# A change to a kernel

A Trainium2 kernel in raw Bass. Each change is traced through the code before it is run; then its result is given, and at the end why.

## The inputs

From the reference program:

~~~python
D_MODEL = 1024
BATCH = 1
SEQ = 256
DEPTH = 1
D_MIX = D_MODEL
D_LRU = D_MIX // 2
D_ATTN = D_MIX - D_LRU
N_LRU_BLOCKS = 8
LRU_BLOCK = D_LRU // N_LRU_BLOCKS
CONV_WIDTH = 4
LRU_C = 8.0
N_HEADS = 8
HEAD_DIM = D_ATTN // N_HEADS
MOBA_BLOCK = 256
MOBA_TOPK = 3
Q_CHUNK = 32
REL_BUCKETS = 32
REL_MAX_DIST = 128
N_GROUPS = 4
EXPERTS_PER_GROUP = 8
N_EXPERTS = N_GROUPS * EXPERTS_PER_GROUP
EXPERT_TOPK = 2
D_EXPERT = 256
MOE_ROWS = 128
LN_EPS = 1e-5
DEEPNORM_ALPHA = (2.0 * DEPTH) ** 0.25
DEEPNORM_BETA = (8.0 * DEPTH) ** -0.25
N_MOD = 6
D_IN_PROJ = 2 * D_LRU + 3 * D_ATTN
DEPTH_2 = 4
N_MIXERS = 3
N_SUB = 3
NORM_EPS = 1e-6
D_FF = 2816
MACARON_W = 0.5
N_A = (DEPTH_2 + 2) // 3
N_B = (DEPTH_2 + 1) // 3
N_C = DEPTH_2 // 3
N_A_VRES = max(N_A - 1, 0)
RW_HEAD = 64
RW_HEADS = D_MODEL // RW_HEAD
RW_DECAY_LORA = max(32, int(round(1.8 * D_MODEL ** 0.5 / 32)) * 32)
RW_AAA_LORA = max(32, int(round(1.8 * D_MODEL ** 0.5 / 32)) * 32)
RW_GN_EPS = 64e-5
MB_GROUPS = 8
def setup_inputs(seed=0):
    out = dict(first_inputs(seed))
    for name, value in second_inputs(seed + 1).items():
        if name != "x":
            out[name + "_2"] = value
    return out
def setup_inputs(seed=0):
    import zlib
    import numpy as np
    out = dict(_drawn_inputs(seed))
    spreads = {}
    factors = {'b_ada': 3.141,
     'conv_b': 7.651,
     'w_gate_a': 2.778,
     'b_gate_a': 8.0,
     'b_gate_x': 8.0,
     'norm_lru_g': 8.0,
     'norm_attn_g': 8.0,
     'b_router_group': 8.0,
     'b_router_expert': 26.595,
     'rw_w1_2': 8.0,
     'rw_w2_2': 8.0,
     'rw_a0_2': 6.151,
     'rw_k_k_2': 3.685,
     'rw_k_a_2': 3.339,
     'rw_ln_w_2': 5.434,
     'rw_ln_b_2': 8.0,
     'rw_v0_2': 64.0,
     'rw_v1_2': 21.52,
     'mb_conv_b_2': 7.457,
     'mb_D_2': 3.614,
     'mb_norm_g_2': 4.056,
     'sw_q_norm_2': 8.0,
     'sw_k_norm_2': 8.0,
     'sw_sinks_2': 64.0,
     'rw_v2_2': 8.0}
    for name, (base, spread) in spreads.items():
        noise = np.random.default_rng([zlib.crc32(name.encode()), seed]).standard_normal(out[name].shape)
        drawn = base * np.exp(spread * noise) if base else spread * noise
        out[name] = jnp.asarray(drawn.astype(out[name].dtype))
    for name, factor in factors.items():
        out[name] = (out[name] * factor).astype(out[name].dtype)
    return out
~~~

## The kernel

This version passes the check below. Parts that the changes do not touch are left out, as marked.

~~~python
from contextlib import ExitStack
import numpy as np
import concourse.bass as bass
from concourse import mybir
P = 128
SEQ = 256
D = 1024
KC = D // P
D_LRU, D_ATTN = 512, 512
HEADS_A, HEAD = 8, 64
REL_BUCKETS, REL_MAX_DIST = 32, 128
N_GROUPS, PER_GROUP = 4, 8
# ... lines 13 to 25 left out
SLOTS, UNIT = 4, 6144
LEVELS = 6
HALF = P // 2
# ... lines 29 to 111 left out
    rows, at = [], 0
# ... lines 113 to 179 left out
    place, at = {}, 0
# ... lines 181 to 188 left out
        at, n = place[name]
# ... lines 190 to 214 left out
    at, n = place["router_b"]
# ... lines 216 to 222 left out
    place, at = {}, 0
# ... lines 224 to 227 left out
def const_array():
# ... lines 229 to 231 left out
        at, n = place[name]
# ... lines 233 to 237 left out
    row, col = i[:, None] % HALF, np.arange(HALF)[None, :]
# ... lines 239 to 268 left out
        self.sem = nc.semaphore(name).__enter__()
        self.before = 0
        self.made = 0
    def count(self, n):
        self.made += n
        return n
    def at(self, k):
        return self.before + k
class Core:
# ... lines 278 to 284 left out
        at = nc.sbuf_base
        self.ring = sb("ring", [P, SLOTS, UNIT])
        self.ring_split = [nc.alloc_sbuf_tensor_at(f"ring_split{q}", [P, UNIT], mybir.dt.float32r, offset=at + 4 * UNIT * q)
                           for q in range(SLOTS)]
        at = nc.sbuf_base
        self.bufs = sb("bufs", [P, 10, 2048])
# ... lines 291 to 295 left out
        at = nc.sbuf_base
        self.w_spare = nc.alloc_sbuf_tensor("w_spare", [P, D], mybir.dt.float32r)
        self.spare = nc.alloc_sbuf_tensor_at("spare", [P, D], F32, offset=at)
        self.consts = sb("consts_sb", [P, const_plan()[0]["band"][0]])
        self.cols = sb("cols_sb", [P, column_plan()[1]])
        self.mod = sb("mod", [P, 9 * KC])
        self.mod_sums = sb("mod_sums", [P, 9 * KC])
# ... lines 303 to 324 left out
        at, n = const_plan()[0][name]
        return self.consts[:, at:at + n]
    def load_const(self, sync, name, dst):
        at, n = const_plan()[0][name]
# ... lines 329 to 331 left out
    def col(self, name):
        at, n = column_plan()[0][name]
        return self.cols[:, at:at + n]
    def event(self, name):
        if name not in self.names:
            self.names[name] = Event(self.nc, name)
        return self.names[name]
# ... lines 339 to 360 left out
        unit, at, n, _ = self.place[key]
# ... lines 362 to 379 left out
def weight_high(core, act, b, key, slots, done):
# ... lines 381 to 383 left out
    unit, at, n, _ = core.place[key]
# ... lines 385 to 387 left out
    act.activation(slots[b % len(slots)], core.ring[:, unit % SLOTS, at:at + n], ACT.Copy).then_inc(high.sem, high.count(1))
# ... lines 389 to 392 left out
    unit, at, n, _ = core.place[key]
# ... lines 394 to 396 left out
def weight_parts(core, b, key, slots, kcs=KC):
    unit, at, n, _ = core.place[key]
# ... lines 399 to 404 left out
def project_split(core, pe, b, key, slots, x, out, done, kcs=KC):
# ... lines 406 to 412 left out
def project_first_pair(core, pe, keys, slots, x, bank, arrived, done, kcs=KC, per=1):
# ... lines 414 to 445 left out
def ada_quarter(core, dve, q, slot, c_row, into):
    done = core.event("ada_step")
    w = slot[:, q * D:(q + 1) * D]
    dve.tensor_tensor_reduce(w, w, c_row, 1.0, 0.0, ALU.mult, ALU.add, into).then_inc(done.sem, 1)
FIRST_HALVES, SECOND_HALVES = 4, 4
def first_ada_stage(core, x_in, cent, squares):
    slots = [core.bufs[:, 4 + 2 * q:6 + 2 * q, :].rearrange("p b n -> p (b n)") for q in range(3)] + [core.ring[:, 2, 0:4 * D]]
    c_row = core.bufs[:, 3, D:2 * D]
# ... lines 454 to 457 left out
    with core.nc.Block() as block:
# ... lines 459 to 461 left out
        c_loaded, silu_ready, step = core.event("c_loaded"), core.event("c_silu"), core.event("ada_step")
# ... lines 463 to 466 left out
        def _(sync):
            sync.dma_start(core.x[:], x_in.rearrange("(c p) t -> p c t", p=P)).then_inc(x_loaded.sem, x_loaded.count(16))
            sync.dma_start(core.consts[:], core.consts_dram[:, 0:const_plan()[0]["band"][0]]).then_inc(consts_loaded.sem, consts_loaded.count(16))
            sync.dma_start(c_row, core.c_rows[0:1, :].to_broadcast([P, D])).then_inc(c_loaded.sem, c_loaded.count(16))
# ... lines 471 to 474 left out
            for k in range(FIRST_HALVES):
                sync.dma_start(slots[k], core.ada[k, :, :]).then_inc(loaded[k].sem, loaded[k].count(16))
# ... lines 477 to 483 left out
        def _(act):
            act.wait_ge(c_loaded.sem, c_loaded.at(16))
            act.activation(c_row, c_row, ACT.Silu).then_inc(silu_ready.sem, silu_ready.count(1))
# ... lines 487 to 519 left out
        def _(dve):
            def quarters(k):
# ... lines 522 to 535 left out
            dve.wait_ge(step.sem, step.at(4 * FIRST_HALVES))
# ... lines 537 to 539 left out
            link(dve.tensor_tensor(core.mod[:, 0:n], core.mod_sums[:, 0:n], core.col("b_ada")[:, 0:n], ALU.add))
# ... lines 541 to 544 left out
def pair_sums(core, pool, squares, squared, paired, per=1, offset=0, pairs=KC // 2):
# ... lines 546 to 549 left out
def token_sums(core, pe, rows, bank, arrived, summed, n=KC, per=1, first=0):
# ... lines 551 to 567 left out
def spread_tokens(core, pe, column, bank, spread, at=0):
# ... lines 569 to 575 left out
        at = t * heads + 2 * c
# ... lines 577 to 585 left out
def root_of_tokens(core, act, turn=0, n=2):
# ... lines 587 to 589 left out
def inverse_root_of_tokens(core, dve, bank, count, eps, turn=0, n=2):
# ... lines 591 to 600 left out
    def __init__(self, core, kind, squares, bank, eps=NORM_EPS, turn=0):
        self.core, self.kind, self.squares, self.bank, self.eps, self.turn = core, kind, squares, bank, eps, turn
# ... lines 603 to 608 left out
        core = self.core
# ... lines 610 to 649 left out
def center_stage(core, cent, squares, gain, shift, dst, pre=None, then=None):
# ... lines 651 to 653 left out
        after = NextNorm(core, then, squares, 6, turn=1) if then else None
# ... lines 655 to 719 left out
def glu_stage(core, key, n, src, residual, ada=None, shift=None, early=0, pre=None, then=None, next_key=None, ahead=None):
# ... lines 721 to 727 left out
    after = NextNorm(core, then, core.buf(6), 0) if then else None
    next_early = 2 if next_key else 0
    with nc.Block() as block:
# ... lines 731 to 734 left out
        step, ada_loaded = core.event("ada_step"), [core.event(f"ada_loaded{q}") for q in range(4)]
        c_loaded, c_ready = core.event("c_loaded"), core.event("c_silu")
        layer, range0, ranges = ada or (0, 0, 0)
        half0 = 2 * (6 + 9 * layer + range0)
        ada_slot = core.bufs[:, 6:8, :].rearrange("p b n -> p (b n)")
        c_row = core.bufs[:, 9, 0:D]
# ... lines 741 to 765 left out
        def _(sync):
            if ranges:
                sync.dma_start(c_row, core.c_rows[1:2, :].to_broadcast([P, D])).then_inc(c_loaded.sem, c_loaded.count(16))
            core.load_ahead(sync, (key, n - 1))
        @block.tensor
        def _(pe):
# ... lines 772 to 775 left out
            def up_products(j, at, ada_half=None):
                if j >= 2:
                    pe.wait_ge(h_ready.sem, h_ready.at(at - 1))
                for b in range(4):
                    number, slot = up_piece(at, b), (b + 1) % 3
# ... lines 781 to 802 left out
            def down_products(j, at, last_unit=False):
                pe.wait_ge(h_low.sem, h_low.at(at))
                for f in range(2):
                    slot = (f + 1) % 3 if last_unit else (f + 2) % 3
# ... lines 807 to 829 left out
        def _(act):
            def high_part(j, b, number, slot):
# ... lines 832 to 835 left out
                nc.scalar.activation(w_split[:, slot, 0, :], piece(j, b), ACT.Copy).then_inc(high.sem, 1)
            def loaded(j, at):
                act.wait_ge(core.loaded[(unit0 + j) % SLOTS].sem, 16 * ((unit0 + j) // SLOTS + 1) + (at - j) * (16 // SLOTS))
            def silu(j, at):
                act.wait_ge(piece_used.sem, piece_used.at(at * 6 - 4) if j else piece_used.at(4))
                nc.scalar.activation(silu_a[j % 2], half(j, 0), ACT.Silu).then_inc(act_done.sem, 1)
            def h_high_part(j, at):
# ... lines 843 to 845 left out
                nc.scalar.activation(h_split[:, j % 2, 0, :, :], h_full, ACT.Copy).then_inc(h_high.sem, 1)
# ... lines 847 to 858 left out
            def load_half(k):
                act.wait_ge(step.sem, step.at(k * 4))
                for q in range(4):
                    act.dma_start(ada_slot[:, q * D:(q + 1) * D],
                                  core.ada[bass.ds(k + half0, 1), :, q * D:(q + 1) * D].rearrange("a p n -> p (a n)"))\
                        .then_inc(ada_loaded[q].sem, 16)
# ... lines 865 to 867 left out
            for c in range(KC):
                if shift is not None:
                    apply_shift(core, act, u_split[:, 0, :, :], src, shift, c, u_high)
                else:
                    act.activation(u_split[:, 0, c, :], src[:, c, :], ACT.Copy).then_inc(u_high.sem, u_high.count(1))
# ... lines 873 to 875 left out
            if ranges:
                act.wait_ge(c_loaded.sem, c_loaded.at(16))
                act.activation(c_row, c_row, ACT.Silu).then_inc(c_ready.sem, c_ready.count(1))
# ... lines 879 to 891 left out
            if ahead:
                act.wait_ge(h_low.sem, h_low.at(n))
                for key, slot in zip(*ahead):
                    unit, at, size, _ = core.place[key]
                    act.wait_ge(core.loaded[unit % SLOTS].sem, 16 * (unit // SLOTS + 1))
                    act.activation(slot, core.ring[:, unit % SLOTS, at:at + size], ACT.Copy).then_inc(high.sem, 1)
# ... lines 898 to 910 left out
        def _(dve):
# ... lines 912 to 925 left out
            def sum_quarter(column, k, q):
                dve.wait_ge(ada_loaded[q].sem, ada_loaded[q].at(k * 16 + 16))
                ada_quarter(core, dve, q, ada_slot, c_row, column)
# ... lines 929 to 934 left out
            def keep_turn(turn):
                dve.wait_ge(step.sem, step.at(turn * 16 + (16 + 4 * odd)))
                dve.tensor_copy(core.mod_sums[:, bass.ds(turn * 16 + (column0 + 4 * odd), 16)], core.mod_part[:])\
                    .then_inc(kept.sem, 1)
            def unit(j, at, ada_half):
                def ada(q):
                    if ada_half is not None:
                        column = edge_column(ada_half, q) if isinstance(ada_half, int) else part_column(j, q)
                        sum_quarter(column, ada_half, q)
# ... lines 944 to 950 left out
                ada(0)
                ada(1)
                low_part(j - 1, 5, down_piece(at, 1), 0)
                freed(down_piece(at, 1) + 1)
                ada(2)
                ada(3)
# ... lines 957 to 976 left out
            if ranges:
                dve.wait_ge(c_ready.sem, c_ready.at(1))
# ... lines 979 to 990 left out
            def ahead_low(b):
                key, slot = ahead[0][b], ahead[1][b]
                unit, at, size, _ = core.place[key]
                dve.wait_ge(high.sem, high.at(6 * n + b + 1))
                nc.vector.tensor_tensor(core.ring_split[unit % SLOTS][:, at:at + size], core.ring[:, unit % SLOTS, at:at + size],
                                        slot.bitcast(F32), ALU.subtract).then_inc(low.sem, 1)
            link = chain(core, dve, "dve")
            if pre:
                dve.wait_ge(step.sem, step.at(8 * ranges))
# ... lines 1000 to 1022 left out
            step.made += 8 * ranges
            core.freed.made += n
    core.end_stage()
    core.split_early = len(ahead[0]) if ahead else 0
# ... lines 1027 to 1036 left out
def first_projection_stage(core, rows, shift, raw, xc, y_act, qk, v_tok):
# ... lines 1038 to 1041 left out
    with core.nc.Block() as block:
        projected, raw_copied, u_high, u_low, convolved, summed = (
# ... lines 1044 to 1051 stand in the diff
        def v_piece(p, low=False):
            unit, at, n, _ = core.place[("w_v", p)]
# ... lines 1054 to 1064 stand in the diff
            sync.wait_ge(u_low.sem, u_low.at(KC))
            core.load_ahead(sync, ("gate_x", 0))
# ... lines 1067 to 1082 left out
        def _(act):
            def evacuate(g):
                act.wait_ge(projected.sem, projected.at(2 * g + 2))
                if g == 2:
                    act.wait_ge(rows_stored.sem, rows_stored.made)
                if g < 4:
# ... lines 1089 to 1095 stand in the diff
            for b in range(3, 16):
# ... lines 1097 to 1111 stand in the diff
            w = core.col("conv_w")
            n = 4 * FIRST_HALVES
            def convolve(g):
# ... lines 1115 to 1117 left out
                for k in range(4):
                    for c in (2 * g, 2 * g + 1):
                        tap, column = raw_rows[:, c, k:k + SEQ], w[:, 4 * k + c:4 * k + c + 1]
                        if k == 0:
                            last = dve.tensor_scalar(xc[:, c, :], tap, column, core.col("conv_b")[:, c:c + 1], ALU.mult, ALU.add)
                        else:
                            last = dve.scalar_tensor_tensor(xc[:, c, :], tap, column, xc[:, c, :], ALU.mult, ALU.add)
# ... lines 1125 to 1135 stand in the diff
                if c in (2, 4, 6):
                    weight_low(core, dve, c // 2 - 1, keys[c // 2 - 1], slots)
                if c:
                    split_low(core, dve, u[1], rows, u[0], shift, c - 1, u_high, u_low)
            split_low(core, dve, u[1], rows, u[0], shift, KC - 1, u_high, u_low)
            for b in range(3, 16):
# ... lines 1142 to 1160 stand in the diff
    neg, pos, e, t, z, sp, c8, nc8 = (s[:, 4 * k:4 * k + 4] for k in range(8))
    with core.nc.Block() as block:
# ... lines 1163 to 1181 left out
        def _(act):
            act.wait_ge(small_in.sem, small_in.at(1))
            act.activation(e, neg, ACT.Exp).then_inc(small_exp.sem, small_exp.count(1))
            for g, (dst, bias) in enumerate(((r, "b_gate_a"), (i, "b_gate_x"))):
                act.wait_ge(gate_sums.sem, gate_sums.at(g + 1))
                for c in range(4):
                    act.activation(dst[:, c, :], bank(g)[:, c, :], ACT.Sigmoid, bias=core.col(bias)[:, c:c + 1])\
# ... lines 1189 to 1217 left out
def attention_stage(core, heads, q, k, v, bias, out, s_buf, p_buf, pt_buf, sinks=None):
# ... lines 1219 to 1222 left out
    with core.nc.Block() as block:
# ... lines 1224 to 1285 left out
        def _(act):
            def exps(h):
# ... lines 1288 to 1290 left out
                for t in range(2):
                    if sinks is not None:
                        act.activation(stat(h, 3)[:, t:t + 1], sinks[:, h:h + 1], ACT.Exp, bias=stat(h, 1)[:, t:t + 1])
                    e = act.activation(p_buf(h)[:, t, :], s_buf(h)[:, t, :], ACT.Exp, bias=stat(h, 1)[:, t:t + 1],
                                       accum_out=stat(h, 2)[:, t:t + 1])
                e.then_inc(exped.sem, exped.count(1))
            def turned_copy(h):
# ... lines 1298 to 1300 left out
                act.activation(pt_buf(h), bank(1, h), ACT.Copy).then_inc(turned_sb.sem, turned_sb.count(1))
            def head_out(h):
                act.wait_ge(attended.sem, attended.at(h + 1))
                base = HEAD * (h % 2)
                act.activation(out(h), bank(2, h)[base:base + HEAD, 0, :], ACT.Copy).then_inc(stored.sem, stored.count(1))
# ... lines 1306 to 1314 left out
    core.end_stage()
def first_output_stage(core, merged, residual, pre, c_row):
# ... lines 1317 to 1323 stand in the diff
        @block.sync
        def _(sync):
            for k in range(count):
                if k >= 2:
                    sync.wait_ge(step.sem, step.at(4 * (k - 1)))
                sync.dma_start(slots[k % 2], core.ada[first + k, :, :]).then_inc(ada_loaded[k % 2].sem, ada_loaded[k % 2].count(16))
# ... lines 1330 to 1336 left out
        def _(dve):
            link = chain(core, dve, "dve")
            pre(dve, link)
            for k in range(count):
                dve.wait_ge(ada_loaded[k % 2].sem, ada_loaded[k % 2].at(16 * (k // 2 + 1)))
                for q in range(4):
                    at = 4 * (first + k) + q
# ... lines 1344 to 1350 stand in the diff
                residual(dve, y, c).then_inc(after.ready.sem, after.ready.count(1))
            after.on_vector(dve)
    core.end_stage()
def output_stage(core, key, n, rows, high, low, slots, residual, pre, next_key=None):
    y = core.psum[:, 0:4, :].rearrange("p b (c t) -> p (b c) t", t=SEQ)
    after = NextNorm(core, "root", core.buf(9), 4)
# ... lines 1357 to 1360 left out
    with core.nc.Block() as block:
# ... lines 1362 to 1374 left out
        def _(act):
            for c in range(0, n, 2):
                act.activation(high[:, c:c + 2, :], rows[:, c:c + 2, :], ACT.Copy).then_inc(u_high.sem, u_high.count(1))
# ... lines 1378 to 1383 left out
            for b in range(next_early):
                act.activation(w_split[:, b, 0, :], piece(b), ACT.Copy).then_inc(w_high.sem, 1)
# ... lines 1386 to 1410 left out
def moe_stage(core, u, residual, gate):
# ... lines 1412 to 1418 left out
    at = 2 * n
# ... lines 1420 to 1432 left out
    over, group = tile(1, G), tile(1, 1)
    slot_gates = tile(WINDOWS, E)
    bc = lambda a, w: a.to_broadcast([P, 2, w])
    u_tok = core.bufs[:, 1, :].rearrange("p (t n) -> p t n", t=2)
    u_win = [core.bufs_split[:, b, :].rearrange("p (h n) -> p h n", h=2) for b in (2, 0)]
    w_high = [core.bufs_split[:, 3 + q // 2, (q % 2) * D:(q % 2 + 1) * D] for q in range(4)]
    places = core.bufs[:, 5, 0:WINDOWS * SEQ].rearrange("p (w t n) -> p w t n", w=WINDOWS, t=2)
    places_t = core.bufs[:, 5, WINDOWS * SEQ:(WINDOWS + 1) * SEQ]
    ada_slot = core.bufs[:, 6:8, :].rearrange("p b n -> p (b n)")
    silu_a = [core.bufs[:, 8, q * SEQ:(q + 1) * SEQ] for q in range(2)]
    hidden = [core.bufs[:, 8, (2 + q) * SEQ:(3 + q) * SEQ] for q in range(2)]
    h_split = core.bufs_split[:, 8, 4 * SEQ:8 * SEQ].rearrange("p (j h n) -> p j h n", j=2, h=2)
    c_row = core.bufs[:, 9, 0:D]
    y_out = core.bufs[:, 9, D:2 * D]
    scaled_y = core.state[:].rearrange("p a n -> p (a n)")
    up = lambda j: core.psum[:, j % 2, :]
    turned = lambda j: core.psum[:, 2 + (j + 1) % 2, 0:SEQ]
    little = core.psum[:, 2, :]
# ... lines 1451 to 1457 stand in the diff
        return 6 * j + 8 + f if j < units - 1 else 6 * units - 2 + f
    def up_ends(j):
# ... lines 1460 to 1466 left out
    def ada_quarters(step):
        return [q for q in (step - first_quarter,) if 0 <= q < quarters]
    with nc.Block() as block:
        routed, softened, soft_in, chosen, ranked, placed, weighted, slot_gated, index_ready = (core.event(x) for x in (
            "routed", "softened", "soft_in", "gate_ready", "gate_turned", "gate_sb", "mixed", "evacuated", "gate_stored"))
# ... lines 1472 to 1474 left out
        u_high, u_low, high, low, piece_used, act_done, h_ready, h_turned, h_high, h_low = (core.event(x) for x in (
# ... lines 1476 to 1485 stand in the diff
            core.group_base = sync.value_load(core.group_index[0:1, 0:1], min_val=0, max_val=G - 1) * E + core.rows[unit0]
            core.load_ahead(sync, ("moe", units - 1))
        @block.tensor
        def _(pe):
# ... lines 1490 to 1563 left out
            for t in range(2):
                pe.matmul(core.psum[:, 0, t * n:(t + 1) * n], ones[0:1, :], core.col("router_b")[0:1, :],
# ... lines 1566 to 1613 left out
        def _(act):
            def high_part(j, b, number):
                if number >= 4:
                    act.wait_ge(piece_used.sem, piece_used.at(number - 3))
                act.activation(w_high[number % 4], piece(j, b), ACT.Copy).then_inc(high.sem, high.count(1))
            def silu(j):
                act.wait_ge(piece_used.sem, piece_used.at(up_ends(j)))
                act.activation(silu_a[j % 2], up(j)[:, 0:D_EXPERT], ACT.Silu).then_inc(act_done.sem, act_done.count(1))
            def hidden_high(j):
# ... lines 1623 to 1625 left out
                act.activation(h_split[:, j % 2, 0, :], turned(j), ACT.Copy).then_inc(h_high.sem, h_high.count(1))
            def window_high(w):
                if w >= 2:
                    act.wait_ge(piece_used.sem, piece_used.at(up_ends(E * (w - 1) - 1)))
                for b in range(2):
                    act.wait_ge(gathered.sem, gathered.at(2 * w + b + 1))
                    act.activation(u_win[w % 2][:, 0, b * 512:(b + 1) * 512], core.psum[:, 6 + b, :], ACT.Copy)\
                        .then_inc(u_high.sem, u_high.count(1))
            def copy_tokens(t):
                act.wait_ge(u_turned.sem, u_turned.at(t + 1))
                for b in range(2):
                    act.activation(u_tok[:, t, b * 512:(b + 1) * 512], core.psum[:, 4 + 2 * t + b, :], ACT.Copy)\
                        .then_inc(tok_copied.sem, tok_copied.count(1))
            def copy_y(w):
# ... lines 1640 to 1642 left out
                for half in range(2):
                    act.activation(y_out[:, half * 512:(half + 1) * 512], y[:, half, :], ACT.Copy).then_inc(y_copied.sem, y_copied.count(1))
            def copy_places(w):
                act.wait_ge(places_turned.sem, places_turned.at(w + 1))
                if w:
                    act.wait_ge(scattered.sem, scattered.at(2 * w))
# ... lines 1649 to 1654 stand in the diff
                    last = act.activation(scaled_y[:, c * SEQ:(c + 1) * SEQ], core.psum[:, 6 + c // 2, (c % 2) * SEQ:(c % 2 + 1) * SEQ],
                                          ACT.Copy, scale=gate[:, 4 * q + c:4 * q + c + 1])
                last.then_inc(y_scaled.sem, y_scaled.count(1))
            def load_quarters(step_of):
# ... lines 1659 to 1665 stand in the diff
            act.wait_ge(core.loaded[unit0 % SLOTS].sem, 16 * (unit0 // SLOTS + 1))
            for b in range(4):
# ... lines 1668 to 1670 left out
            act.activation(ge, ge, ACT.Exp).then_inc(softened.sem, softened.count(1))
            copy_tokens(1)
# ... lines 1673 to 1679 stand in the diff
                if j < units:
                    act.wait_ge(core.loaded[(unit0 + j) % SLOTS].sem, 16 * ((unit0 + j) // SLOTS + 1))
# ... lines 1682 to 1689 left out
                if j == 2:
                    act.activation(core.x[:], core.x[:], ACT.Copy, scale=ALPHA)
# ... lines 1692 to 1701 left out
                if j >= first_quarter:
# ... lines 1703 to 1713 left out
        def _(dve):
            link = chain(core, dve, "dve")
            def first_hot(hot, x, top, rank_, width):
                link(dve.tensor_tensor(hot, x, bc(top, width), ALU.is_equal))
                link(dve.tensor_tensor(hot, hot, rank_.unsqueeze(1).to_broadcast([P, 2, width]), ALU.mult))
# ... lines 1719 to 1735 left out
            def hidden_low(j):
                dve.wait_ge(h_high.sem, h_high.at(j + 1))
                dve.tensor_tensor(h_split[:, j % 2, 1, :], turned(j), h_split[:, j % 2, 0, :].bitcast(F32), ALU.subtract)\
# ... lines 1739 to 1745 stand in the diff
                link(dve.memset(rank_g[:, k:k + 1], float(G - k)))
            dve.wait_ge(routed.sem, routed.at(1))
# ... lines 1748 to 1754 left out
            for t in range(2):
                link(dve.tensor_tensor(picked[:, t, :, :], le[:, t, :, :], hot_g[:, t, :].unsqueeze(2).to_broadcast([P, G, E]), ALU.mult))
# ... lines 1757 to 1763 left out
            for t in range(2):
                dve.tensor_tensor(places[:, :, t, :], little[:, P:2 * P].unsqueeze(1).to_broadcast([P, WINDOWS, P]),
                                  place_in[:, t, :].unsqueeze(2).to_broadcast([P, WINDOWS, P]), ALU.is_equal)\
# ... lines 1767 to 1793 left out
            for j in range(1, units + 1):
# ... lines 1795 to 1809 left out
                for q in ada_quarters(j):
                    if q == 0:
# ... lines 1812 to 1817 stand in the diff
                    dve.wait_ge(y_done.sem, y_done.at(c // 2 + 1))
                residual(dve, y_all, c).then_inc(after.ready.sem, after.ready.count(1))
            after.on_vector(dve)
    core.end_stage()
def first_block(core, x_in):
    spare = core.ring[:, SLOTS - 1, 0:4096].rearrange("p (a c t) -> p a c t", a=2, t=SEQ)
    first_ada_stage(core, x_in, spare[:, 0, :, :], spare[:, 1, :, :])
    sh1, sc1, g1, sh2, sc2, g2 = (core.mod[:, v * KC:(v + 1) * KC] for v in range(6))
# ... lines 1826 to 1829 left out
    first_projection_stage(core, spare[:, 0, :, :], sh1, core.bufs[:, 4, :], xc, y_act, qk, v_tok)
# ... lines 1831 to 1840 left out
    pair_norm_stage(core, core.buf(0), core.buf(9), (core.col("norm_lru_g"), core.col("norm_attn_g")))
# ... lines 1842 to 1848 left out
    first_output_stage(core, core.buf(0), residual(g1), alpha, core.bufs[:, 3, D:2 * D])
    center_stage(core, core.buf(1), core.buf(2), core.col("ln1_g"), core.col("ln1_b"), core.x, one_plus(sc2), "mean")
    center_stage(core, core.buf(1), core.buf(2), core.gain, sh2, u)
    moe_stage(core, u, residual(g2), g2)
    center_stage(core, core.buf(0), core.buf(1), core.col("ln2_g"), core.col("ln2_b"), core.x, first_gain, "root")
def window_projection_stage(core, rows, shift, qk, v_tok, squares, gains):
# ... lines 1855 to 1857 left out
    with core.nc.Block() as block:
# ... lines 1859 to 1865 left out
        def slot(c):
# ... lines 1867 to 1871 left out
        def _(sync):
            core.load_ahead(sync, ("sw_v", 0))
            core.load_const(sync, "band", core.bufs[:, 7, D:D + 2 * SEQ])
        @block.tensor
        def _(pe):
# ... lines 1877 to 1882 left out
            for b in range(2, 12):
                if b in (6, 8, 10):
                    sums(b // 2 - 3)
                project_split(core, pe, b, keys[b], slots, u, slot(b), projected)
# ... lines 1887 to 1900 left out
        def _(act):
            def evacuate(g):
                act.wait_ge(projected.sem, projected.at(2 * g + 2))
                pair = core.psum[:, g, :].rearrange("p (c t) -> p c t", t=SEQ)
                act.activation(qk[:, 2 * g:2 * g + 2, :], pair, ACT.Copy)
# ... lines 1906 to 1916 left out
            act.activation(v_high_part, v_piece(), ACT.Copy).then_inc(v_high.sem, v_high.count(1))
# ... lines 1918 to 1969 left out
def rwkv_wide_stage(core, n, h, dx, xs, outs, narrow_inputs, shift):
# ... lines 1971 to 1974 left out
    v, gate, first = outs[1], core.buf(3), core.buf(9)
# ... lines 1976 to 1979 left out
    with core.nc.Block() as block:
        projected, evacuated, shifted, dx_ready, mixed, x_high, x_low, narrow_sums, narrow_ready, gated = (core.event(s) for s in (
            "projected", "evacuated", "norm_shifted", "dx_ready", "mixed", "x_high", "x_low", "narrow_sums", "narrow_ready", "gate_sums"))
        gate_ready, first_read, v_stored = core.event("gate_ready"), core.event("v_first_read"), core.event("v_first_stored")
# ... lines 1984 to 1998 left out
        def _(pe):
# ... lines 2000 to 2007 left out
            def gate_pairs(q):
                pe.wait_ge(narrow_ready.sem, narrow_ready.at(1))
                if q:
                    pe.wait_ge(gate_ready.sem, gate_ready.at(2))
# ... lines 2012 to 2030 left out
        def _(act):
            def evacuate(g):
                act.wait_ge(projected.sem, projected.at(2 * g + 2))
                c = 2 * (g % 4)
                act.activation(outs[g // 4][:, c:c + 2, :], pair(g), ACT.Copy).then_inc(evacuated.sem, evacuated.count(1))
# ... lines 2036 to 2043 left out
            for c in range(KC):
                act.wait_ge(mixed.sem, mixed.at(c + 1))
                act.activation(highs[0][:, c, :], xs(0)[:, c, :], ACT.Copy).then_inc(x_high.sem, x_high.count(1))
            weight_high(core, act, 2, keys[2], slots, projected)
            for b in range(3, B):
# ... lines 2049 to 2055 left out
                if b == 2 * KC + 2:
                    if n:
                        act.wait_ge(narrow_sums.sem, narrow_sums.at(1))
                        act.activation(narrow, core.psum[0:32, 6, 0:SEQ], ACT.Copy).then_inc(narrow_ready.sem, narrow_ready.count(1))
                        act.dma_start(first, core.v_first).then_inc(first_read.sem, first_read.count(16))
# ... lines 2061 to 2063 left out
                if n and b in (2 * KC + 4, 2 * KC + 5):
                    for q in range(2 * (b - 2 * KC - 4), 2 * (b - 2 * KC - 4) + 2):
# ... lines 2066 to 2068 left out
                        e.then_inc(gate_ready.sem, gate_ready.count(1))
# ... lines 2070 to 2072 left out
        def _(dve):
# ... lines 2074 to 2102 left out
            for b in range(3, B):
# ... lines 2104 to 2118 left out
                if n and b == 2 * KC + 5:
                    dve.wait_ge(gate_ready.sem, gate_ready.at(4))
# ... lines 2121 to 2131 left out
        at = RW_HEADS - 2 - 2 * c
# ... lines 2133 to 2373 left out
        wait = lambda eng, name, count: eng.wait_ge(sig[name].sem, sig[name].at(count))
# ... lines 2375 to 2783 left out
def mamba_projection_stage(core, rows, shift, z, xbc, raw, dt_raw):
# ... lines 2785 to 2789 left out
    with core.nc.Block() as block:
# ... lines 2791 to 2814 left out
        def _(act):
# ... lines 2816 to 2832 left out
            for g in range(pairs):
                weights(2 * g + 4)
                act.wait_ge(projected.sem, projected.at(2 * g + 2))
                if g < z_pairs:
                    act.activation(z[:, 2 * g:2 * g + 2, :], pair(g), ACT.Silu).then_inc(evacuated.sem, evacuated.count(1))
# ... lines 2838 to 2844 left out
                act.activation(raws[q % 3][:, :, 3:], pair(g), ACT.Copy).then_inc(evacuated.sem, evacuated.count(1))
# ... lines 2846 to 3131 left out
EARLY_RANGES = 4
# ... lines 3133 to 3136 left out
        made = (slice(0, EARLY_RANGES * KC), slice(EARLY_RANGES * KC, 9 * KC))[sub]
# ... lines 3138 to 3141 left out
def layer_ffn(core, i, s, early, next_key=None, ahead=None):
# ... lines 3143 to 3151 left out
    glu_stage(core, f"ffn{i}{s}", D_FF // GLU, core.buf(0), residual,
              ada=None if last else (i + 1, 0, EARLY_RANGES) if s else (i, EARLY_RANGES, 9 - EARLY_RANGES), shift=shift, early=early, pre=pre,
              then=None if last else "root", next_key=next_key, ahead=ahead)
def layer(core, i):
    first = ("r0", "mb_in", "sw_qk", "r1")[i]
    layer_ffn(core, i, 0, early=2 if i else 0, ahead=([(first, 0), (first, 1)], core.weight_slots(8)[0:2]))
    (rwkv, mamba, window_attention)[i % 3](core, i)
    layer_ffn(core, i, 1, early=0 if i % 3 == 1 else 3, next_key=f"ffn{i + 1}0" if i + 1 < DEPTH_2 else None)
def build(nc, place, fill, parts, stream, ada, c_rows, cols, consts, rel_bias, x_in, out):
    core = Core(nc, stream, cols, consts, place, fill)
    core.rel_bias, core.ada = rel_bias, ada
    core.c_rows = c_rows
    core.scratch = nc.dram_tensor("bias_rows", (P, HEADS_A, 2 * SEQ), F32, kind="Internal").ap()
    core.v_first = nc.dram_tensor("v_first", (P, KC, SEQ), F32, kind="Internal").ap()
# ... lines 3166 to 3176 left out
    rows, count = stream_rows(place, fill)
    stream = np.zeros((count, P, UNIT), np.float32)
    weights = weight_arrays(inp)
    for key, (unit, at, n, _) in place.items():
# ... lines 3181 to 3198 left out
~~~

## The check

Each version is built for the chip and then run in the instruction-level simulator with its race detector on. The run must end, and the outputs must be finite and agree with the reference within bounds. A version can fail by a data race, a semaphore race, a deadlock, NaN or inf, wrong values, a read of memory that it has not written, or a refusal by the build. The simulator fills memory that was never written with NaN and refuses most reads of bytes that still belong to an earlier tile.

## Change 1, to the kernel above

~~~diff
--- before.py
+++ after.py
@@ -1044,8 +1044,10 @@
             core.event(s) for s in ("projected", "raw_copied", "u_high", "u_low", "convolved", "first_sums"))
         rows_stored = core.event("rows_stored")
         v_high, v_low = core.event("v_high"), core.event("v_low")
-        step, ada_loaded = core.event("ada_step"), [core.event(f"ada_rest_loaded{q}") for q in range(2)]
-        ada_slots = [core.bufs[:, 6 + q, :] for q in range(2)]
+        quarters = 4 * SECOND_HALVES
+        step, ada_product = core.event("ada_step"), core.event("ada_product")
+        ada_slots = [core.bufs[:, q, h * D:(h + 1) * D] for q, h in ((7, 0), (7, 1), (5, 1), (1, 1), (6, 0), (6, 1))]
+        ada_loaded = [core.event(f"ada_rest_loaded{q}") for q in range(len(ada_slots))]
         c_row = core.bufs[:, 3, D:2 * D]
         def pair(g):
             return core.psum[:, g, :].rearrange("p (c t) -> p c t", t=SEQ)
@@ -1054,11 +1056,10 @@
             return core.ring_split[unit % SLOTS][:, at:at + n] if low else core.ring[:, unit % SLOTS, at:at + n]
         @block.gpsimd
         def _(pool):
-            for k in range(2 * SECOND_HALVES):
-                if k >= 2:
-                    pool.wait_ge(step.sem, step.at(2 * (k - 1)))
-                pool.dma_start(ada_slots[k % 2], core.ada[FIRST_HALVES + k // 2, :, 2 * (k % 2) * D:2 * (k % 2 + 1) * D])\
-                    .then_inc(ada_loaded[k % 2].sem, ada_loaded[k % 2].count(16))
+            for s in range(quarters):
+                slot = s % len(ada_slots)
+                pool.wait_ge(ada_loaded[slot].sem, ada_loaded[slot].at(16 * (s // len(ada_slots) + 1)))
+                pool.tensor_tensor(ada_slots[slot], ada_slots[slot], c_row, ALU.mult).then_inc(ada_product.sem, ada_product.count(1))
         @block.sync
         def _(sync):
             core.load_ahead(sync, None, SLOTS - 1)
@@ -1089,7 +1090,26 @@
                     act.activation(y_act[:, 2 * g - 4:2 * g - 2, :], pair(g), ACT.Gelu_apprx_tanh)
                 else:
                     act.activation(qk[:, 2 * g - 8:2 * g - 6, :], pair(g), ACT.Copy)
+            def load_quarter(s):
+                slot = s % len(ada_slots)
+                if s >= len(ada_slots):
+                    act.wait_ge(step.sem, step.at(s - len(ada_slots) + 1))
+                act.dma_start(ada_slots[slot], core.ada[FIRST_HALVES + s // 4, :, (s % 4) * D:(s % 4 + 1) * D])\
+                    .then_inc(ada_loaded[slot].sem, ada_loaded[slot].count(16))
+            def sum_quarter(s):
+                slot = s % len(ada_slots)
+                act.wait_ge(ada_product.sem, ada_product.at(s + 1))
+                act.activation(ada_slots[slot], ada_slots[slot], ACT.Copy, accum_out=core.mod_sums[:, n + s:n + s + 1])\
+                    .then_inc(step.sem, step.count(1))
+                if s and s - 1 + len(ada_slots) < quarters:
+                    load_quarter(s - 1 + len(ada_slots))
+            n = 4 * FIRST_HALVES
+            for s in (0, 1, 2, 4, 5):
+                load_quarter(s)
             for c in range(KC):
+                if c == 6:
+                    act.wait_ge(rows_stored.sem, rows_stored.made)
+                    load_quarter(3)
                 apply_shift(core, act, u[0], rows, shift, c, u_high)
                 if c in (0, 2, 4):
                     weight_high(core, act, c // 2, keys[c // 2], slots, projected)
@@ -1097,15 +1117,18 @@
                 weight_high(core, act, b, keys[b], slots, projected)
                 if b % 2 == 0 and b >= 8:
                     evacuate(b // 2 - 2)
+                sum_quarter(b - 3)
             for p in range(2):
                 unit = core.place[("w_v", p)][0]
                 act.wait_ge(core.loaded[unit % SLOTS].sem, 16 * (unit // SLOTS + 1))
                 if p == 0:
                     act.wait_ge(convolved.sem, convolved.at(2))
                 else:
-                    act.wait_ge(step.sem, step.at(8 * SECOND_HALVES // 2))
+                    act.wait_ge(step.sem, step.at(12))
                 act.activation(v_slots[p], v_piece(p), ACT.Copy).then_inc(v_high.sem, v_high.count(1))
+                sum_quarter(13 + p)
                 evacuate(6 + p)
+            sum_quarter(15)
         @block.vector
         def _(dve):
             link = chain(core, dve, "dve")
@@ -1125,11 +1148,6 @@
                     if k < 3:
                         link(last)
                 last.then_inc(convolved.sem, convolved.count(1))
-            def sum_pair(k):
-                dve.wait_ge(ada_loaded[k % 2].sem, ada_loaded[k % 2].at(16 * (k // 2 + 1)))
-                for q in range(2):
-                    at = n + 2 * k + q
-                    ada_quarter(core, dve, q, ada_slots[k % 2], c_row, core.mod_sums[:, at:at + 1])
             link(dve.memset(raw_rows[:, :, 0:3], 0.0))
             for c in range(KC):
                 apply_root(core, dve, rows, rows, core.gain, c)
@@ -1142,19 +1160,16 @@
                 weight_low(core, dve, b, keys[b], slots)
                 if b in (4, 6):
                     convolve(b // 2 - 2)
-                if 7 <= b < 7 + 2 * SECOND_HALVES:
-                    sum_pair(b - 7)
-            step.made += 8 * SECOND_HALVES // 2
             for p in range(2):
                 dve.wait_ge(v_high.sem, v_high.at(p + 1))
                 dve.tensor_tensor(v_piece(p, low=True), v_piece(p), v_slots[p].bitcast(F32), ALU.subtract)\
                     .then_inc(v_low.sem, v_low.count(1))
-            dve.wait_ge(step.sem, step.made)
-            m = n + 8 * SECOND_HALVES // 2
-            dve.tensor_tensor(core.mod[:, n:m], core.mod_sums[:, n:m], core.col("b_ada")[:, n:m], ALU.add)
             dve.wait_ge(projected.sem, projected.at(18))
             for t in range(2):
                 dve.tensor_copy(v_tok[:, t, :], core.psum[:, t, :])
+            dve.wait_ge(step.sem, step.at(quarters))
+            m = n + quarters
+            dve.tensor_tensor(core.mod[:, n:m], core.mod_sums[:, n:m], core.col("b_ada")[:, n:m], ALU.add)
     core.end_stage()
 def lru_stage(core, xc, y_act, out, r, i, a, th, u, bias):
     lam, s = core.col("lam"), core.small
@@ -1317,7 +1332,7 @@
     y = core.psum[:, 0:4, :].rearrange("p b (c t) -> p (b c) t", t=SEQ)
     after = NextNorm(core, "mean", None, 4)
     slots = [core.bufs[:, 4 + 2 * q:6 + 2 * q, :].rearrange("p b n -> p (b n)") for q in range(2)]
-    first, count = FIRST_HALVES + SECOND_HALVES, 12 - FIRST_HALVES - SECOND_HALVES
+    first, count = FIRST_HALVES + SECOND_HALVES, 10 - FIRST_HALVES - SECOND_HALVES
     with core.nc.Block() as block:
         projected, step = core.event("projected"), core.event("ada_step")
         ada_loaded = [core.event(f"ada_loaded{q}") for q in range(2)]
@@ -1344,7 +1359,7 @@
                     ada_quarter(core, dve, q, slots[k % 2], c_row, core.mod_sums[:, at:at + 1])
             step.made += 4 * count
             dve.wait_ge(step.sem, step.made)
-            dve.tensor_tensor(core.mod[:, 4 * first:6 * KC], core.mod_sums[:, 4 * first:6 * KC], core.col("b_ada")[:, 4 * first:6 * KC], ALU.add)
+            dve.tensor_tensor(core.mod[:, 4 * first:5 * KC], core.mod_sums[:, 4 * first:5 * KC], core.col("b_ada")[:, 4 * first:5 * KC], ALU.add)
             for c in range(KC):
                 if c % 2 == 0:
                     dve.wait_ge(projected.sem, projected.at(c + 2))
@@ -1451,7 +1466,9 @@
     y = core.psum[:, 4:6, :]
     y_all = core.psum[:, 4:8, :].rearrange("p b (c t) -> p (b c) t", t=SEQ)
     after = NextNorm(core, "mean", None, 0)
-    first_quarter, quarters = 2, 4 * 2 * EARLY_RANGES
+    gate_quarters = KC
+    first_quarter, quarters = 1, gate_quarters + 4 * 2 * EARLY_RANGES
+    gate_c_row = core.spare[:]
     def up_piece(j, b):
         return 6 * j - 2 + b if j else b
     def down_piece(j, f):
@@ -1476,10 +1493,11 @@
             "u_high", "u_low", "w_high", "w_low", "piece_used", "glu_silu", "glu_hidden", "norm_applied", "h_high", "h_low"))
         y_done = core.event("glu_down_done")
         step, ada_loaded = core.event("ada_step"), [core.event(f"ada_loaded{q}") for q in range(4)]
-        c_loaded, c_ready = core.event("c_loaded"), core.event("c_silu")
+        c_loaded, c_ready, gate_ready = core.event("c_loaded"), core.event("c_silu"), core.event("gate_range")
         @block.sync
         def _(sync):
             core.load_ahead(sync, ("router", 0))
+            sync.dma_start(gate_c_row, core.c_rows[0:1, :].to_broadcast([P, D])).then_inc(c_loaded.sem, c_loaded.count(16))
             sync.dma_start(c_row, core.c_rows[1:2, :].to_broadcast([P, D])).then_inc(c_loaded.sem, c_loaded.count(16))
             core.load_ahead(sync, None, unit0 + N_EXPERTS)
             sync.wait_ge(index_ready.sem, index_ready.at(1))
@@ -1649,6 +1667,8 @@
                 act.activation(places_t, core.psum[:, 6, 0:SEQ], ACT.Copy).then_inc(places_copied.sem, places_copied.count(1))
             def scale_y(w, q):
                 act.wait_ge(scattered.sem, scattered.at(2 * w + q + 1))
+                if w == 0 and q == 0:
+                    act.wait_ge(gate_ready.sem, gate_ready.at(1))
                 if w or q:
                     act.wait_ge(x_added.sem, x_added.at(2 * w + q))
                 for c in range(4):
@@ -1659,7 +1679,7 @@
                 for q in ada_quarters(step_of):
                     if q >= 4:
                         act.wait_ge(step.sem, step.at(q - 3))
-                    act.dma_start(ada_slot[:, (q % 4) * D:(q % 4 + 1) * D], core.ada[12 + q // 4, :, (q % 4) * D:(q % 4 + 1) * D])\
+                    act.dma_start(ada_slot[:, (q % 4) * D:(q % 4 + 1) * D], core.ada[10 + q // 4, :, (q % 4) * D:(q % 4 + 1) * D])\
                         .then_inc(ada_loaded[q % 4].sem, ada_loaded[q % 4].count(16))
             for ahead in range(3):
                 load_quarters(first_quarter + ahead)
@@ -1673,7 +1693,8 @@
             window_high(0)
             act.wait_ge(soft_in.sem, soft_in.at(2))
             act.activation(ed, ed, ACT.Exp).then_inc(softened.sem, softened.count(1))
-            act.wait_ge(c_loaded.sem, c_loaded.at(16))
+            act.wait_ge(c_loaded.sem, c_loaded.at(32))
+            act.activation(gate_c_row, gate_c_row, ACT.Silu)
             act.activation(c_row, c_row, ACT.Silu).then_inc(c_ready.sem, c_ready.count(1))
             for j in range(1, units + 1):
                 v, e = divmod(j, E)
@@ -1739,7 +1760,15 @@
                     .then_inc(h_low.sem, h_low.count(1))
             def sum_quarter(q):
                 dve.wait_ge(ada_loaded[q % 4].sem, ada_loaded[q % 4].at(16 * (q // 4 + 1)))
-                ada_quarter(core, dve, q % 4, ada_slot, c_row, core.mod_sums[:, q:q + 1])
+                if q < gate_quarters:
+                    ada_quarter(core, dve, q % 4, ada_slot, gate_c_row, core.mod_sums[:, 5 * KC + q:5 * KC + q + 1])
+                else:
+                    at = q - gate_quarters
+                    ada_quarter(core, dve, q % 4, ada_slot, c_row, core.mod_sums[:, at:at + 1])
+                if q == gate_quarters - 1:
+                    dve.wait_ge(step.sem, step.at(gate_quarters))
+                    dve.tensor_tensor(core.mod[:, 5 * KC:6 * KC], core.mod_sums[:, 5 * KC:6 * KC], core.col("b_ada")[:, 5 * KC:6 * KC], ALU.add)\
+                        .then_inc(gate_ready.sem, gate_ready.count(1))
             for k in range(E):
                 link(dve.memset(rank[:, k:k + 1], float(E - k)))
             for k in range(G):
@@ -1812,6 +1841,7 @@
                         dve.wait_ge(c_ready.sem, c_ready.at(1))
                     sum_quarter(q)
             step.made += quarters
+            dve.wait_ge(gate_ready.sem, gate_ready.at(1))
             dve.wait_ge(x_added.sem, x_added.at(2 * WINDOWS - 2))
             for c in range(KC):
                 if c % 2 == 0:
~~~

### Trace

1. The diff, hunk by hunk.
 - Projection setup: six ada quarter slots, `(7,0),(7,1),(5,1),(1,1),(6,0),(6,1)` of `bufs`; six `ada_rest_loaded` events; new `ada_product`.
 - gpsimd: DMA issue is replaced by a product of slot and `c_row`.
 - scalar: `load_quarter` and `sum_quarter` added; a `rows_stored` wait at c == 6; `v_slots[1]` waits `step.at(12)`.
 - vector: `sum_pair` and `step.made += 16` removed; the `mod` add moves after the `v_tok` copies.
 - Output stage: `count` becomes 2; `mod` is written for columns 32 to 40 only.
 - MoE: eight gate quarters precede 32 layer quarters; a second condition row goes into `core.spare`; new event `gate_range`; ada indices start at 10; the last hunk adds a wait before the residual.

2. Slot rotation in the projection. Quarter s uses slot s % 6. Loads 0, 1, 2, 4, 5 are issued first and load 3 at c == 6. `sum_quarter(s)` issues load s+5 when `s and s - 1 + len(ada_slots) < quarters`, so s = 1 issues 6, s = 5 issues 10 and s = 10 issues 15; s = 11 issues none. All 16 are issued once. Load s waits `step.at(s - 5)`: load 6 waits 1, meaning sum 0 is complete; load 15 waits 10, meaning sum 9 is complete. Slot 0 for load 6 was last touched by product 0 and sum 0, so the overwrite is ordered.

3. Are the per-slot DMA semaphores exact? The gpsimd waits at 16 * (s // 6 + 1): s = 0 waits 16, s = 6 waits 32, s = 12 waits 48. A second load into one slot starts only after the first was consumed, so no two DMAs in flight share a semaphore, which is the hazard the Trainium skill's DMA page names. For slot 3 the first load is issued later, but product 3 simply waits for it. The sum waits `ada_product.at(s + 1)`, and each product increments on its own instruction. The gpsimd operands are SBUF only, and `tensor_tensor` is an operation it has.

4. Can the scalar engine deadlock with gpsimd? In the b loop, b = 3 calls sum 0, b = 6 sum 3, b = 15 sum 12; p = 0 calls 13, p = 1 calls 14, then 15. Product 3 needs load 3, issued at c == 6, before b = 3. Product 15 needs load 15, issued in sum 10 at b = 13. The gpsimd block waits only for loads, and each load a sum depends on precedes it on the scalar queue. `rows_stored.made` was already required by `evacuate(2)` on this engine. There is no cycle.

5. Does `v_slots[1]` meet a slot still in use? The old wait was for all sixteen increments; the new one is 12. Sums 0 to 11 include the last uses of slots 4 (s = 4, 10) and 5 (s = 5, 11), which are the whole of `bufs[:, 6]`. The other four slots run on to s = 12 to 15. The wait suits a `v_slots[1]` in buffer 6; the definition is in a left-out line. When p = 1 is reached sum 13 has been issued, so the value 12 will come.

6. Do the new half buffers `(5,1)` and `(1,1)` overlap something else? The places of `xc`, `y_act`, `qk`, `v_tok`, `u` and the weight slots are left out. What is printed: `raw` is buffer 4, `c_row` is the second half of buffer 3, and `xc`, `y_act` and `v_tok` hold 1024 columns each, half a buffer. `(1,1)` is loaded only after `rows_stored`, matching the wait `evacuate` makes before `y_act`. No printed line puts a tenant in either half.

7. The `v_tok` copies now precede the step wait. If `v_tok` lay in `(5,1)` or `(1,1)` the copies could meet late sums. No printed line says so; the copies keep `projected.at(18)`. This remains the least visible point of this stage.

8. Results and counts. Sum s writes `mod_sums[:, 16 + s]` through `accum_out`, from half 4 + s // 4, quarter s % 4, the columns the old code wrote. `step.count(1)` sixteen times replaces the removed `made += 16`, so `made` is unchanged. The vector engine waits `step.at(16)` and adds columns 16 to 32. Attention already uses `accum_out` as a fresh row sum. `c_row` still holds the silu row.

9. Output stage. `first` = 8 and `count` = 2 give halves 8 and 9, sums 32 to 39, `made += 8`, `mod` 32 to 40. That is `sc2`, which the next `center_stage` reads through `one_plus(sc2)`; `sh2` is 24 to 32, already made. Columns 40 to 48 are `g2`, handed to `moe_stage` alone. Is `g2` read before it is made? Its printed readers are `scale_y` and possibly the residual.

10. MoE quarter count. `quarters` = 8 + 32 = 40, and q = j - 1 over j = 1 to `units`. The old code needed steps 2 to 33, so `units` is at least 33; as `units` is windows times 8, it is at least 40. Last trip j = 40 gives q = 39, exactly enough. Loads: q = 0 reads half 10, q = 7 half 11, q = 8 half 12, q = 39 half 19. The old range was 12 to 19. Layer sums land at 0 to 31 and gate sums at 40 to 47, so neither overwrites the other. `made += 40` matches 40 increments.

11. Condition rows. Both DMAs raise `c_loaded`, and the scalar engine waits `at(32)`, the full total. Silu on the gate row precedes silu on `c_row`, whose increment is `c_ready`; the Trainium skill's PSUM page calls the ScalarE queue strict FIFO. The vector engine waits `c_ready` when q == 0, ahead of the first read. Is `core.spare` otherwise used in this stage? No printed MoE line uses it or `w_spare`; its 1024 fp32 columns fit the row, and the DMA writes them first.

12. Gate ordering. At q == 7 the vector engine waits `step.at(8)`, its own eight increments, adds, and raises `gate_range` to 1. `scale_y(0, 0)` waits it, and the later scalings follow on the same queue. Could it block? The gate needs vector trip j = 8 and loads issued about j = 5. `scale_y(0, 0)` already needs `scattered`, after window 0's units 0 to 7, whose hidden parts that engine makes. Its exact place is in left-out lines, but the load it needs is earlier. The vector wait before the residual covers its own read of `mod`.

13. Load-ahead with `first_quarter` = 1. Three prefetches give q = 0 to 2, with no step wait. Load q waits `step.at(q - 3)`: q = 4 waits 1, given by trip j = 1, the same distance as before. `gate_range` is a new event name, apart from `gate_ready`, already used by `chosen`.

14. No fault follows from the printed lines. The riskiest new access is the scalar DMA into `(1,1)` and `(5,1)` in the projection, closed for the former by the `rows_stored` wait and for reuse by `step.at(s - 5)`; the remaining risk is an unseen tenant of those halves or of `spare`. The forecast is a pass.

Verdict before the run: it passes the check (chance of passing: 75 in 100).

### Result

The version passed the check. It also gave the right result on a Trainium2 chip.

## Why change 1 passed

A near version failed with a data race:

~~~text
RaceCondition: Single-core race (core 0)
WRITE(bufs) without proper synchronization with prior op READ(bufs) that updates rows_stored to 16, but this WRITE only waited on rows_stored >= 0. Both are SDMA packets (numbered per (queue, engine) ring, over the whole run, in the order their producers registered them): prior is packets on HWDGE queue of SP (qSPDynamicHW) engines 0,1,2,3,4,5,6,7,8,9,10,11,12,13,14,15 (#12 on engine 0); current is packets on HWDGE queue of Activation (qActDynamicHW) engines 0,1,2,3,4,5,6,7,8,9,10,11,12,13,14,15 (#2 on engine 0): different DMA queues, and nothing but a waited semaphore orders packets across qu [cut]
[cut]
~~~

From that version to this one:

~~~diff
--- before.py
+++ after.py
@@ -1047,5 +1047,5 @@
         quarters = 4 * SECOND_HALVES
         step, ada_product = core.event("ada_step"), core.event("ada_product")
-        ada_slots = [core.bufs[:, q, h * D:(h + 1) * D] for q, h in ((7, 0), (7, 1), (1, 1), (5, 1), (6, 0), (6, 1))]
+        ada_slots = [core.bufs[:, q, h * D:(h + 1) * D] for q, h in ((7, 0), (7, 1), (5, 1), (1, 1), (6, 0), (6, 1))]
         ada_loaded = [core.event(f"ada_rest_loaded{q}") for q in range(len(ada_slots))]
         c_row = core.bufs[:, 3, D:2 * D]
@@ -1105,7 +1105,10 @@
                     load_quarter(s - 1 + len(ada_slots))
             n = 4 * FIRST_HALVES
-            for s in range(len(ada_slots)):
+            for s in (0, 1, 2, 4, 5):
                 load_quarter(s)
             for c in range(KC):
+                if c == 6:
+                    act.wait_ge(rows_stored.sem, rows_stored.made)
+                    load_quarter(3)
                 apply_shift(core, act, u[0], rows, shift, c, u_high)
                 if c in (0, 2, 4):
~~~

The easiest place to break was the early load into `core.bufs[:, 1, D:2 * D]`, the `(1, 1)` half. An SP DMA counted by `rows_stored` was still reading `bufs`. The Activation queue could overwrite that memory, because the two queues have no order between them.

In the near version `(1, 1)` stood third in `ada_slots`, and `for s in range(len(ada_slots))` issued all six loads at once. The message reports a WRITE on qActDynamicHW that "only waited on rows_stored >= 0", against a READ on qSPDynamicHW that raises `rows_stored` to 16. It does not name the half. The passing version settles it: it still issues the first loads of the other five halves early, with no wait on `rows_stored`, and no race is raised, so the half is `(1, 1)`.

This version swaps the two halves, so `(1, 1)` becomes slot 3. It loads slots 0, 1, 2, 4 and 5 early, and issues `load_quarter(3)` at c == 6, after `act.wait_ge(rows_stored.sem, rows_stored.made)`. Load 9 reuses slot 3 later, behind `step.at(4)`.

The deciding rule comes from the message: different DMA queues are ordered only by a waited semaphore. The Trainium skill's DMA page agrees: nothing orders DMAs across the engines, and the completion semaphore must be waited on. The chip result was right for this version; no chip result is shown for the near version.

The trace in hindsight. Step 6 decided it, with step 14: `(1,1)` is loaded only after `rows_stored`, and that wait is what the near version lacked. 

Step 6 rested on left-out buffer places for `(5,1)`; the pass settles that its early, unguarded load met no conflict in the run. Step 5 guessed that `v_slots[1]` lies in buffer 6, and step 7 left the place of `v_tok` open. The pass shows that `step.at(12)` and the earlier `v_tok` copies raised no race, without showing the places. Step 10 inferred at least 40 units from the old count, and step 12 the place of `scale_y`; the run ending with right values supports both.

To carry over. When prefetches move to another DMA queue and into new buffer halves, check for each half which earlier DMA may still be reading it, and that the issuing engine waits on that DMA's full completion count before the load.
